# Two transformer layers: sliding-window and differential attention, each with an MLP

A Trainium2 kernel in raw Bass, and a series of changes to it. Each change is traced through the code, then its result is given.

The kernel runs a sliding-window attention layer and a differential attention layer, each followed by an MLP, over 16 meta tokens and 256 sequence tokens. Weights arrive in groups of four units. For each unit the scalar engine writes a rounded half with `split_hi`, the vector engine writes the remainder with `split_lo`, and the tensor engine multiplies both and raises `units_used`, which frees the unit's slot for the next group. At the start `x_turn` transposes the 16 chunks of the input through PSUM banks 4 to 7, interleaved with the first units. The same banks later hold the lambda sums, attention scores and transposed values, so their reuse is ordered by counting semaphores such as `h_ready`, `lam_ready` and `v_out_ready`. The vector engine orders many of its own dependent steps with the `Tally` object `own`.

## The inputs

The reference program's inputs, by name, type and shape:

~~~text
x: float32 [1, 256, 2048]
meta_tokens: float32 [16, 2048]
mix_pre_g: float32 [2, 2048]
mix_post_g: float32 [2, 2048]
ffn_pre_g: float32 [2, 2048]
ffn_post_g: float32 [2, 2048]
swa_w_in: float32 [1, 2048, 3072]
swa_sinks: float32 [1, 32]
swa_w_out: float32 [1, 2048, 2048]
diff_w_in: float32 [1, 2048, 6144]
diff_lam_q1: float32 [1, 128]
diff_lam_k1: float32 [1, 128]
diff_lam_q2: float32 [1, 128]
diff_lam_k2: float32 [1, 128]
diff_subln_g: float32 [1, 256]
diff_w_out: float32 [1, 2048, 2048]
conv_w_pw1: float32 [0, 2048, 4096]
conv_b_pw1: float32 [0, 4096]
conv_w_dw: float32 [0, 31, 2048]
conv_b_dw: float32 [0, 2048]
conv_ln_g: float32 [0, 2048]
conv_ln_b: float32 [0, 2048]
conv_w_pw2: float32 [0, 2048, 2048]
conv_b_pw2: float32 [0, 2048]
mla_w_in: float32 [0, 2048, 1088]
mla_q_norm_g: float32 [0, 512]
mla_kv_norm_g: float32 [0, 512]
mla_w_uq: float32 [0, 512, 3072]
mla_w_ukv: float32 [0, 512, 4096]
mla_w_out: float32 [0, 2048, 2048]
ffn_w1: float32 [2, 2048, 8192]
ffn_w2: float32 [2, 8192, 2048]
~~~

## The kernel

This version passes the check below. Parts that the changes do not touch are left out, as marked.

~~~python
from contextlib import ExitStack, contextmanager
import math
import numpy as np
import concourse.bass as bass
from concourse import mybir
from concourse.alu_op_type import AluOpType as ALU
F32 = mybir.dt.float32
F32R = mybir.dt.float32r
ACT = mybir.ActivationFunctionType
AX = mybir.AxisListType
P = 128
D = 2048
SEQ = 256
META = 16
L = META + SEQ
KC = D // P
D_FF = 4 * D
NORM_EPS = 1e-6
LN_EPS = 1e-5
CHUNK = 64
NQ = SEQ // CHUNK
UNITS = 4
UK = KC // UNITS
GW = 256
GT = GW // P
SWA_DH = 64
SWA_KV = 8
SWA_PAIRS = SWA_KV // 2
KV_GROUPS = 2 * SWA_KV * SWA_DH // GW
META_PAD = 32
SWA_WIN = 2 * CHUNK
SWA_KEYS = META + SWA_WIN
DIFF_HEADS = 8
PANEL = D // GW
BLOCKS = D_FF // D
G_SWA = 0
G_SWA_Q = G_SWA + KV_GROUPS
G_WOUT0 = G_SWA_Q + PANEL
G_FFN0 = G_WOUT0 + PANEL
G_DIFF = G_FFN0 + 2 * PANEL * BLOCKS
G_WOUT1 = G_DIFF + 3 * DIFF_HEADS
G_FFN1 = G_WOUT1 + PANEL
GROUPS = G_FFN1 + 2 * PANEL * BLOCKS
LAMBDA_INIT = 0.8 - 0.6 * math.exp(-0.3)
GAIN_LOADS = 4
SMALL_LOADS = 4 + 1 + 1
MIX_PRE, MIX_POST, FFN_PRE, FFN_POST = range(4)
ATT0, ATT1, AUX, STAT = 4, 5, 6, 7
SWA_N = [META + CHUNK] + [SWA_KEYS] * 3
SWA_OFF = [0, 80, 224, 368]
DIFF_N = [META + CHUNK * (c + 1) for c in range(NQ)]
DIFF_BANK = [ATT0, ATT1, ATT1, ATT0]
DIFF_OFF = [0, 0, DIFF_N[1], DIFF_N[0]]
DIFF_PAD = [META + P, META + P, META + 2 * P, META + 2 * P]
DIFF_AT = [0, 144, 288, 560]
DIFF_P = 832
H_BLOCKS = [(0, 1), (1, 2)] + [(c, c + 2) for c in range(2, KC, 2)]
Y_STEPS = PANEL + 1
BY_CHUNK = [(g, s) for s in range(UNITS) for g in range(2)]
LATE_LAST = [(g, s) for g in range(2) for s in range(UNITS - 1)] + [(0, UNITS - 1), (1, UNITS - 1)]
FIRST_DONE = 6
SPLITS = {3: [3], 7: [4], 11: [5, 6], 15: [7]}
FIRST_SPLITS = {5: [0], 7: [1], 9: [2], 11: [3], 13: [4], 15: [5, 6, 7]}
def column(which, layer, c):
    return which * 2 * KC + layer * KC + c
class Tally:
    def __init__(self, eng, sem):
        self.eng, self.sem, self.value, self.marks = eng, sem, 0, 0
    def mark(self, instruction):
        instruction.then_inc(self.sem, 1)
        self.value = self.value + 1
        self.marks += 1
    def wait(self):
        self.eng.wait_ge(self.sem, self.value)
    @contextmanager
    def turns(self, i, count, per):
        before, marks = self.value, self.marks
        self.value = before + i * per
# ... lines 79 to 81 left out
def trunk(nc, a, out):
    ctx = ExitStack()
    with ctx:
        def sb(name, shape, dt=F32):
            return ctx.enter_context(nc.sbuf_tensor(name, shape, dt))
        def sem(name):
            return ctx.enter_context(nc.semaphore(name))
        ps = ctx.enter_context(nc.psum_tensor("ps", [P, 8, 512], F32))
# ... lines 90 to 159 left out
        def v_tiles(j):
            return (relu, sq)[j // 2][:, j % 2, :]
        v_first = sq_sum[:, :, :].rearrange("p m t -> p (m t)")[:, 0:SWA_PAIRS * P]
        meta_rows = [pt_win[0:META, :, :].rearrange("p t k -> p (t k)"), kv[0:META, 0:D // 2]]
        def swa_o(t, e):
            return ps[0:SWA_DH, ATT0 + t, :].rearrange("p (c e r) -> p c e r", c=NQ, e=2)[:, :, e, :]
        def swa_z(z, e, tile):
            return z[CHUNK * e:CHUNK * (e + 1), tile, META:L].rearrange("p o (c r) -> p (o c) r", c=NQ)
        def meta_o(e):
            return ps[0:SWA_DH, STAT, 2 * P:3 * P].rearrange("p (g e t r) -> p g e t r", g=2, e=2, t=2)[:, :, e, :, :]
        def meta_z(z, e, tiles):
            return z[CHUNK * e:CHUNK * (e + 1), tiles, 0:META].rearrange("p (g t) r -> p g t r", g=2)
# ... lines 172 to 262 left out
        X = slice(META, L)
        A = slice(0, L)
# ... lines 265 to 271 left out
            def load(G, src):
                for s in range(UNITS):
                    load_unit(UNITS * G + s, src, s)
# ... lines 275 to 290 left out
            def swa_cols(col):
                return swa_in[:, :, bass.ds(col, GW)]
# ... lines 293 to 313 left out
            def diff_cols(part, hd):
                return diff_in[:, :, bass.ds(part * D + hd * GW, GW)]
# ... lines 316 to 330 left out
        def _(pool):
# ... lines 332 to 348 left out
            def h_sum(B):
                pool.wait_ge(h_sq_ready, KC * B + 2)
                pool.tensor_tensor(pre_sum[:, :], y[:, 0, :], y[:, 1, :], ALU.add).then_inc(summed, 1)
                for c in range(2, KC):
                    pool.wait_ge(h_sq_ready, KC * B + c + 1)
                    pool.wait_ge(summed, (KC - 1) * B + c - 1)
                    pool.tensor_tensor(pre_sum[:, :], pre_sum[:, :], y[:, c, :], ALU.add).then_inc(summed, 1)
                pool.wait_ge(summed, (KC - 1) * (B + 1))
                pool.sem_inc(pre_sum_ready, 1)
# ... lines 358 to 378 left out
        def _(pe):
# ... lines 380 to 390 left out
            def unit(u, slot, G, s, parity, hi, lo, tok, ready=None):
# ... lines 392 to 406 left out
                last.then_inc(units_used, 1)
            def group(G, parity, hi, lo, tok, ready=None, at=None):
                for s in range(UNITS):
                    unit(UNITS * G + s, s, G, s, parity, hi, lo, tok, ready)
                    for work in (at or {}).get(s, ()):
                        work()
            def two_groups(G, order, hi, lo, tok, ready, at=None):
                for i, (g, s) in enumerate(order):
                    unit(UNITS * G + i, i % UNITS, G + g, s, g, hi, lo, tok, ready)
                    for work in (at or {}).get(i, ()):
                        work()
            def x_chunk(B):
                return lambda c: pe.wait_ge(x_ready, KC * B + c + 1)
            def pre_stat_sum(B, n=L):
                pe.wait_ge(pre_sum_ready, B + 1)
                pe.matmul(ps[:, STAT, 0:n], ones[:, :], pre_sum[:, L - n:L], start=True,
                          stop=True).then_inc(pre_stat, 1)
# ... lines 424 to 436 left out
            pe.wait_ge(gains_in, 16 * GAIN_LOADS)
            pe.transpose(ps[:, 0, 0:P], gain_rows[:, :], ident[:, :]).then_inc(cols_done, 1)
            def x_turn(chunks):
                for c in chunks:
                    half, c_half = c // (KC // 2), c % (KC // 2)
                    if c_half == 0:
                        pe.wait_ge(rows_in[half], 16 * 3)
                    if c >= 4:
                        pe.wait_ge(h_ready, c - 3)
                    b = 4 + c % 4
                    pe.transpose(ps[:, b, 0:META], meta_rows[half][:, P * c_half:P * (c_half + 1)],
                                 ident[0:META, 0:META])
                    for r in range(2):
                        last = pe.transpose(ps[:, b, META + P * r:META + P * (r + 1)],
                                            rows[:, r, P * c:P * (c + 1)], ident[:, :])
                    last.then_inc(turned, 1)
            def lambda_turn():
                pe.wait_ge(small_in, 16 * SMALL_LOADS)
                pe.wait_ge(h_ready, KC)
                pe.transpose(ps[:, ATT1, 0:6], lam_rows[:, :], ident[0:6, 0:6]).then_inc(cols_done, 1)
            def lambda_sums():
                pe.wait_ge(cols_ready, 3)
                pe.wait_ge(h_ready, KC)
                pe.matmul(ps[:, ATT0, 0:2], ones[:, :], lam_prod[:, :], start=True, stop=True).then_inc(cols_done, 1)
            x_turn(range(0, 10))
            def v_turn(j):
                pe.wait_ge(v_out_ready, j // 2 + 1)
                src = v_tiles(j)
                for w in range(3):
                    t0 = META + CHUNK * w
                    pe.transpose(ps[:, ATT0 + j, P * w:P * (w + 1)], src[:, t0:t0 + P], ident[:, :])
                last = pe.transpose(ps[:, ATT0 + j, 3 * P:4 * P], v_first[:, P * j:P * (j + 1)], ident[:, :])
                last.then_inc(v_turned, 1)
            def swa_scores(j, g):
                pe.wait_ge(q_ready, 2 * j + g + 1)
                n = 4 * j + 2 * g
                if not isinstance(n, int) or n > 0:
                    pe.wait_ge(o_ready, n)
                k0 = (2 * j + g) * L
                for t in range(2):
                    for c in range(NQ):
# ... lines 478 to 480 left out
                        for at, nk in keys:
                            last = pe.matmul(ps[:, ATT0 + t, col:col + nk], qc, k_all[:, bass.ds(k0 + at, nk)],
                                             start=True, stop=True)
                            col += nk
# ... lines 485 to 490 left out
            def swa_turn(n):
                for t in range(2):
                    pe.wait_ge(pn_ready, n + t + 1)
                    for c in range(NQ):
                        last = pe.transpose(ps[:, ATT0 + t, P * c:P * (c + 1)], p_win[:, t, c, META:], ident[:, :])
                    last.then_inc(pt_done, 1)
                for t in range(2):
                    last = pe.transpose(ps[:, AUX, P * t:P * (t + 1)], p_keys[:, t].rearrange("p c k -> p (c k)"),
                                        ident[:, :])
                last.then_inc(pk_done, 1)
            def swa_values(j, g):
                n = 4 * j + 2 * g
                pe.wait_ge(pair_v_ready, 2 * (j + 1))
                pe.wait_ge(pt_keys_ready, 2 * j + g + 1)
                for t in range(2):
                    pe.wait_ge(pt_win_ready, n + t + 1)
                    pe.sem_inc(begun, 1)
                    for c in range(NQ):
                        cols = slice(P * c, P * (c + 1))
                        o = ps[0:SWA_DH, ATT0 + t, cols]
                        dv = slice(SWA_DH * g, SWA_DH * (g + 1))
                        pe.matmul(o, vz[:, c, dv], pt_keys[:, t, :],
                                  start=True, stop=False)
                        win = slice(P * max(c - 1, 0) + SWA_DH * g, P * max(c - 1, 0) + SWA_DH * (g + 1))
                        last = pe.matmul(o, vw[:, win], pt_win[:, t, cols], start=False, stop=True)
                    last.then_inc(pv_done, 1)
            def meta_turn(j):
                pe.wait_ge(mpn_ready, j + 1)
                pe.transpose(ps[0:META, STAT, P:2 * P], p_meta[:, :], ident[:, :]).then_inc(mpt_done, 1)
            def meta_values(j):
                pe.wait_ge(mpt_ready, j + 1)
                pe.sem_inc(begun, 1)
                for g in range(2):
                    last = pe.matmul(ps[0:SWA_DH, STAT, 2 * P + CHUNK * g:2 * P + CHUNK * (g + 1)],
                                     vz[:, 0, SWA_DH * g:SWA_DH * (g + 1)],
                                     pt_mq[:, CHUNK * g:CHUNK * (g + 1)], start=True, stop=True)
                last.then_inc(mpv_done, 1)
            def first(j):
                return {0: [lambda: swa_scores(j, 0)], 2: [lambda: swa_turn(4 * j)],
                        3: [lambda: swa_values(j, 0)]}
            def second(j):
                return {0: [lambda: swa_scores(j, 1), lambda: meta_scores(j)],
                        2: [lambda: swa_turn(4 * j + 2), lambda: meta_turn(j)],
                        3: [lambda: swa_values(j, 1), lambda: meta_values(j)]}
            two_groups(G_SWA, BY_CHUNK, x_hi, x_lo, A, x_chunk(0), {
                0: [lambda: x_turn(range(10, 12))], 1: [lambda: x_turn(range(12, 16))],
                6: [lambda: pre_stat_sum(0)], 7: [lambda_turn]})
            group(G_SWA + 2, 0, x_hi, x_lo, A, at={0: [lambda_sums]})
            group(G_SWA + 3, 1, x_hi, x_lo, A, at={1: [lambda: v_turn(0)], 2: [lambda: v_turn(1)]})
            group(G_SWA_Q, 0, x_hi, x_lo, A, at={1: [lambda: v_turn(2)], 2: [lambda: v_turn(3)]})
            pe.wait_ge(v_ready, SWA_PAIRS)
            group(G_SWA_Q + 1, 1, x_hi, x_lo, A, at=first(0))
            with pe.Fori(1, SWA_PAIRS) as j:
                group(G_SWA_Q + 2 * j, 0, x_hi, x_lo, A, at=second(j - 1))
                group(G_SWA_Q + 2 * j + 1, 1, x_hi, x_lo, A, at=first(j))
            def panel(G, hi, lo, tok, ready=None, order=None, at=None):
                if order:
                    two_groups(G, order, hi, lo, tok, ready, at)
                else:
                    group(G, 0, hi, lo, tok, ready)
                    group(G + 1, 1, hi, lo, tok)
                with pe.Fori(1, PANEL // 2 - 1) as i:
                    group(G + 2 * i, 0, hi, lo, tok)
                    group(G + 2 * i + 1, 1, hi, lo, tok)
                group(G + PANEL - 2, 0, hi, lo, tok)
            def mlp(G, layer, tok, B, p):
                n = tok.stop - tok.start
                def z_chunk(b):
                    z0 = PANEL * (BLOCKS * layer + b)
                    return lambda c: pe.wait_ge(z_ready, z0 + c // GT + 1) if c % GT == 0 else None
                def blocks(b, ready=None, order=None, at=None):
                    G1 = G + 2 * PANEL * b
                    panel(G1, x_hi, x_lo, tok, ready, order, at)
                    group(G1 + PANEL - 1, 1, x_hi, x_lo, tok)
                    panel(G1 + PANEL, z_hi, z_lo, tok, z_chunk(b))
# ... lines 566 to 578 left out
            def z_parts(c):
                pe.wait_ge(o_ready, c + 1)
                pe.wait_ge(mo_ready, c // 4 + 1)
# ... lines 582 to 638 left out
            def head(hd, o, at=None):
                G = G_DIFF + 2 + 3 * hd
# ... lines 641 to 649 left out
            def diff_z(c):
                pe.wait_ge(do_ready, c // 2 + 1)
# ... lines 652 to 665 left out
        def _(act):
            own = Tally(act, sca)
            def split_hi(G, s):
                act.wait_ge(landed[s], 16 * (G + 1))
                if not isinstance(G, int) or G > 0:
                    act.wait_ge(units_used, UNITS * (G - 1) + s + 1)
                act.activation(w_hi[:, s], raw[:, s], ACT.Copy).then_inc(hi_ready, 1)
            def slot(G, at=None, following=UNITS):
                for s in range(UNITS):
                    if s < following:
                        split_hi(G + 1, s)
                    for work in (at or {}).get(s, ()):
                        work()
            def two_slots(G, at):
                slot(G, at)
                slot(G + 1, {i - UNITS: work for i, work in at.items()})
            def x_split(B, c, gain):
                act.wait_ge(h_ready, KC * B + c + 1)
                act.activation(x_hi[:, c, :], h[:, c, :], ACT.Copy,
                               scale=gains[:, gain + c:gain + c + 1]).then_inc(x_hi_ready, 1)
            def operand(B, G, gain):
                for c in range(KC):
                    x_split(B, c, gain)
                    h_square(c)
                    for u in (SPLITS if B else FIRST_SPLITS).get(c, ()):
                        split_hi(G + u // UNITS, u % UNITS)
            def use_table(func):
                act.activation(table[:, 0:1], table[:, 1:2], func)
            def h_square(c):
                act.activation(y[:, c, :], h[:, c, :], ACT.Square).then_inc(h_sq_ready, 1)
            def pre_root(B, n=L):
                act.wait_ge(pre_stat, B + 1)
                act.activation(std[:, L - n:L], ps[:, STAT, 0:n], ACT.Sqrt, bias=eps_norm,
                               scale=1.0 / D).then_inc(pre_std, 1)
            eps_norm = eps[:, 0:1]
            eps_ln = eps[:, 1:2]
            for i, name in enumerate(("mix_pre_g", "mix_post_g", "ffn_pre_g", "ffn_post_g")):
                act.dma_start(gain_rows[2 * KC * i:2 * KC * (i + 1), :],
                              a[name].rearrange("l (c p) -> (l c) p", p=P)).then_inc(gains_in, 16)
            act.wait_ge(eps_ready, 3)
            use_table(ACT.Sqrt)
            act.wait_ge(cols_ready, 1)
            operand(0, G_SWA, column(MIX_PRE, 0, 0))
            def swa_exp(n):
                for t in range(2):
                    act.wait_ge(neg_ready, n + t + 1)
                    for c in range(NQ):
                        act.activation(p_win[:, t, c, 0:SWA_N[c]],
                                       ps[:, ATT0 + t, SWA_OFF[c]:SWA_OFF[c] + SWA_N[c]], ACT.Exp,
                                       bias=neg[:, t, c:c + 1], scale=SWA_DH ** -0.5,
                                       accum_out=total[:, t, c:c + 1])
                    act.activation(e_sink[:, t, :], neg[:, t, :], ACT.Exp,
                                   bias=sink_at(n, t)).then_inc(p_ready, 1)
            def sink_at(n, t):
                return sink[:, bass.ds(n + t, 1)]
            def meta_exp(j):
                act.wait_ge(mneg_ready, j + 1)
                for g in range(2):
                    half = slice(CHUNK * g, CHUNK * (g + 1))
                    act.activation(p_meta[half, :], ps[half, STAT, META * g:META * (g + 1)], ACT.Exp,
                                   bias=mq[half, 2:3], scale=SWA_DH ** -0.5, accum_out=mq[half, 3:4])
                act.activation(mq[:, 4:5], mq[:, 2:3], ACT.Exp,
                               bias=sink_meta[:, bass.ds(j, 1)]).then_inc(mp_ready, 1)
            def swa_pt_keys(i):
                act.wait_ge(pk_done, i + 1)
                act.activation(pt_keys[:, :, :], ps[:, AUX, 0:2 * P].rearrange("p (t r) -> p t r", t=2),
                               ACT.Copy).then_inc(pt_keys_ready, 1)
            def swa_o_hi(n):
                for t in range(2):
                    act.wait_ge(pv_done, n + t + 1)
                    for e in range(2):
                        last = act.activation(swa_z(z_hi, e, bass.ds(n + t, 1)), swa_o(t, e), ACT.Copy)
                    last.then_inc(o_hi_ready, 1)
            def meta_o_hi(j):
                act.wait_ge(mpv_done, j + 1)
                for e in range(2):
                    last = act.activation(meta_z(z_hi, e, bass.ds(4 * j, 4)), meta_o(e), ACT.Copy)
                last.then_inc(mo_hi_ready, 1)
            def first(j):
                n = 4 * j
                return {0: [lambda: swa_exp(n)], 2: [lambda: swa_pt_keys(2 * j)], 3: [lambda: swa_o_hi(n)]}
            def second(j):
                n = 4 * j + 2
                return {0: [lambda: swa_exp(n), lambda: meta_exp(j)], 2: [lambda: swa_pt_keys(2 * j + 1)],
                        3: [lambda: swa_o_hi(n), lambda: meta_o_hi(j)]}
            slot(G_SWA + 1, {0: [lambda: pre_root(0), lambda: use_table(ACT.Exp)]})
            act.wait_ge(cols_done, 3)
            act.activation(lam_exp[:, :], ps[:, ATT0, 0:2], ACT.Exp).then_inc(lam_ready, 1)
            act.wait_ge(sinks_ready, 1)
            slot(G_SWA + 2)
            slot(G_SWA + 3)
            slot(G_SWA_Q)
            slot(G_SWA_Q + 1, first(0))
            with act.Fori(1, SWA_PAIRS) as j:
                slot(G_SWA_Q + 2 * j, second(j - 1))
                slot(G_SWA_Q + 2 * j + 1, first(j))
            def y_square(p, i, gain):
                act.wait_ge(y_ready, Y_STEPS * p + i + 1)
                act.activation(sq[:, :, :], y[:, bass.ds(GT * i, GT), :], ACT.Square).then_inc(y_sq_ready, 1)
                act.wait_ge(y_sq_ready, Y_STEPS * p + i + 1)
                for m in range(GT):
                    y_gain(bass.ds(GT * i + m, 1), bass.ds(gain + GT * i + m, 1))
            def y_gain(chunk, at):
                act.activation(y[:, chunk, :], y[:, chunk, :], ACT.Copy, scale=gains[:, at]).then_inc(y_gained, 1)
            def final_panel(G, p, gain, following=UNITS - 1, at=None):
                if at is not None:
                    two_slots(G, {**at, FIRST_DONE + 1: [lambda: y_square(p, 0, gain)]})
                    y_square(p, 1, gain)
# ... lines 774 to 778 left out
                for m in range(GT):
                    act.wait_ge(y_ready, Y_STEPS * p + PANEL + m)
                    act.activation(sq[:, m, :], y[:, KC - GT + m, :], ACT.Square).then_inc(y_sq_ready, 1)
                act.wait_ge(y_sq_ready, Y_STEPS * (p + 1))
                for m in range(GT):
# ... lines 784 to 790 left out
            def mlp(G, layer, p, B, n, gain, following=UNITS - 1):
                def hidden(b, i):
                    act.wait_ge(relu_ready, PANEL * (BLOCKS * layer + b) + i + 1)
                    own.mark(act.activation(sq[:, :, :], relu[:, :, :], ACT.Square))
                    own.wait()
                    act.activation(z_hi[:, bass.ds(GT * i, GT), :], sq[:, :, :], ACT.Copy).then_inc(z_hi_ready, 1)
                def up(b, i0=0):
# ... lines 798 to 812 left out
            def boundary(B, G, p, gain):
                post_root(p, A if p < 2 else X)
                operand(B, G, gain)
# ... lines 816 to 832 left out
            def diff_square(hd):
                act.wait_ge(dpv_done, hd + 1)
                act.activation(o_sq, ps[:, STAT, :].rearrange("p (f t) -> p f t", f=2),
                               ACT.Square).then_inc(o_sq_ready, 1)
            def diff_root(hd):
                act.wait_ge(o_stat, hd + 1)
                act.activation(std[:, 0:SEQ], ps[:, ATT0, 0:SEQ], ACT.Sqrt, bias=eps_ln,
                               scale=1.0 / GW).then_inc(o_std, 1)
            def diff_o_hi(hd):
                act.wait_ge(on_ready, hd + 1)
                act.activation(z_hi[:, bass.ds(2 * hd, 2), X], o_norm, ACT.Copy).then_inc(do_hi_ready, 1)
# ... lines 844 to 847 left out
            def head(hd):
                slot(G_DIFF + 2 + 3 * hd)
                slot(G_DIFF + 3 + 3 * hd, first(hd))
                slot(G_DIFF + 4 + 3 * hd, second(hd))
# ... lines 852 to 864 left out
        def _(dve):
            own = Tally(dve, vec)
            def split_lo(G, s):
                dve.wait_ge(hi_ready, UNITS * G + s + 1)
                dve.tensor_tensor(w_lo[:, s], raw[:, s], w_hi[:, s].bitcast(F32), ALU.subtract).then_inc(lo_ready, 1)
            def slot(G, ended=None, at=None, following=UNITS):
                for s in range(UNITS):
                    if s == UNITS - 1 and ended:
                        group_done(G)
                        ended()
                    if s < following:
                        split_lo(G + 1, s)
                    for work in (at or {}).get(s, ()):
                        work()
# ... lines 879 to 883 left out
            def first_done(G):
                dve.wait_ge(units_used, UNITS * G + FIRST_DONE + 1)
            def group_done(G):
                dve.wait_ge(units_used, UNITS * (G + 1))
            def scaled(out_, pair, tok):
                n = tok.stop - tok.start
                return dve.tensor_tensor(out_, ps[:, 2 * pair:2 * pair + 2, 0:n],
                                         rstd[:, tok].unsqueeze(1).broadcast_to([P, 2, n]), ALU.mult)
            def x_lo_split(B, c, gain):
                dve.wait_ge(x_hi_ready, KC * B + c + 1)
                dve.scalar_tensor_tensor(x_lo[:, c, :], h[:, c, :], gains[:, gain + c:gain + c + 1],
                                         x_hi[:, c, :].bitcast(F32), ALU.mult, ALU.subtract).then_inc(x_ready, 1)
            def pre_inverse(B):
                dve.wait_ge(pre_std, B + 1)
                own.mark(dve.reciprocal(rstd[:, :], std[:, :]))
                own.wait()
            dve.memset(eps[:, 0:1], NORM_EPS).then_inc(eps_ready, 1)
            dve.memset(eps[:, 1:2], LN_EPS).then_inc(eps_ready, 1)
            dve.memset(table[:, :], 1.0).then_inc(eps_ready, 1)
            own.mark(dve.memset(map_sign[:, :], 1.0))
            dve.wait_ge(cols_done, 1)
            dve.tensor_copy(gains[:, :], ps[:, 0, 0:P]).then_inc(cols_ready, 1)
            for c in range(KC + 1):
# ... lines 907 to 913 left out
            def sinks():
                dve.wait_ge(cols_done, 2)
                dve.tensor_copy(lam_cols[:, :], ps[:, ATT1, 0:6]).then_inc(cols_ready, 1)
                dve.wait_ge(cols_ready, 2)
                own.mark(dve.tensor_scalar(sub_gain[:, :], lam_cols[:, 4:6], 1.0 - LAMBDA_INIT, None, ALU.mult))
                dve.tensor_tensor(lam_prod[:, :], lam_cols[:, 0:4:2], lam_cols[:, 1:4:2], ALU.mult).then_inc(cols_ready, 1)
                dve.wait_ge(small_in, 16 * SMALL_LOADS)
                for e in range(2):
                    half = slice(CHUNK * e, CHUNK * (e + 1))
                    own.mark(dve.tensor_copy(sink[half, :], sink_rows[half, e:2 * KC:2]))
                dve.wait_ge(consts, 6)
                own.mark(dve.tensor_reduce(chunk_rows[:, :], ident[:, :].rearrange("p (c k) -> p c k", c=NQ)[:, :, 0:META],
                                           AX.X, ALU.add))
                own.mark(dve.tensor_reduce(row_tile[:, :], ident[:, :].rearrange("p (a t b) -> p t a b", a=4, t=2),
                                           AX.XY, ALU.add))
                own.wait()
                for g in range(2):
                    for e in range(2):
                        r = slice(32 * (2 * g + e), 32 * (2 * g + e) + 32)
                        of_tile = [sink_rows[r, 4 * g + 2 * t + e:2 * KC:8] for t in range(2)]
                        own.mark(dve.tensor_scalar(sink_part[r, :], of_tile[0], row_tile[r, 0:1], None, ALU.mult))
                        own.wait()
                        own.mark(dve.scalar_tensor_tensor(sink_meta[r, :], of_tile[1], row_tile[r, 1:2],
                                                          sink_part[r, :], ALU.mult, ALU.add))
                own.wait()
                dve.sem_inc(sinks_ready, 1)
                dve.wait_ge(lam_ready, 1)
                own.mark(dve.scalar_tensor_tensor(map_sign[CHUNK:P, :], lam_exp[CHUNK:P, 1:2], -LAMBDA_INIT,
                                                  lam_exp[CHUNK:P, 0:1], ALU.add, ALU.subtract))
            def k_out(i):
                for g in range(2):
                    src = slice(CHUNK * g, CHUNK * (g + 1))
                    for e in range(2):
                        dst = k_heads[CHUNK * e:CHUNK * (e + 1), 4 * i + g:4 * i + g + 3:2, :]
                        last = dve.tensor_tensor(dst, ps[src, 2 * i:2 * i + 2, 0:L],
                                                 rstd[src, :].unsqueeze(1).broadcast_to([CHUNK, 2, L]), ALU.mult)
                last.then_inc(k_ready, 1)
                free(k_ready, i + 1)
            def v_out(i):
                first_v = v_first.rearrange("p (j c k) -> p j c k", j=SWA_PAIRS, c=NQ)[:, 2 * i:2 * i + 2]
                wide = [P, 2, NQ, META_PAD]
                dve.tensor_tensor(first_v, ps[:, 2 * i:2 * i + 2, 0:META_PAD].unsqueeze(2).broadcast_to(wide),
                                  rstd[:, 0:META_PAD].unsqueeze(1).unsqueeze(1).broadcast_to(wide), ALU.mult)
                scaled((relu, sq)[i][:, :, :], i, A).then_inc(v_out_ready, 1)
                free(v_out_ready, i + 1)
            def free(made, value):
                dve.wait_ge(made, value)
                dve.sem_inc(drained, 1)
            def q_out(i, parity):
                for e in range(2):
                    half = slice(CHUNK * e, CHUNK * (e + 1))
                    src = ps[half, 2 * parity:2 * parity + 2, :]
                    qm = q_meta[half, CHUNK * parity:CHUNK * (parity + 1)].rearrange("p (e t r) -> p t e r", e=2, t=2)
                    dve.tensor_tensor(qm[:, :, e, :], src[:, :, 0:META],
                                      rstd[half, 0:META].unsqueeze(1).broadcast_to([CHUNK, 2, META]), ALU.mult)
                    for t in range(2):
                        last = dve.tensor_tensor(qz[half, t, :, e, :],
                                                 src[:, t, META:L].rearrange("p (c r) -> p c r", c=NQ),
                                                 rstd[half, META:L].rearrange("p (c r) -> p c r", c=NQ), ALU.mult)
                last.then_inc(q_ready, 1)
                free(q_ready, i + 1)
            def v_turn_out(j):
                dve.wait_ge(v_turned, j + 1)
                dve.tensor_copy(v_wins[:, 3 * P * j:3 * P * (j + 1)], ps[:, ATT0 + j, 0:3 * P])
                dve.tensor_copy(v_meta[:, P * j:P * (j + 1)], ps[:, ATT0 + j, 3 * P:4 * P]).then_inc(v_ready, 1)
            def swa_max(n):
                for t in range(2):
# ... lines 981 to 983 left out
                    own.mark(dve.tensor_reduce(mx[:, t, 1:NQ],
                                               ps[:, b, SWA_N[0]:].rearrange("p (c k) -> p c k", k=SWA_KEYS),
                                               AX.X, ALU.max))
                    own.wait()
                    own.mark(dve.tensor_scalar(top[:, t, :], mx[:, t, :], SWA_DH ** -0.5,
                                               sink[:, bass.ds(n + t, 1)], ALU.mult, ALU.max))
                    own.wait()
                    dve.tensor_scalar(neg[:, t, :], top[:, t, :], -1.0, None, ALU.mult).then_inc(neg_ready, 1)
            def meta_max(j):
                dve.wait_ge(ms_done, j + 1)
                for g in range(2):
                    half = slice(CHUNK * g, CHUNK * (g + 1))
                    own.mark(dve.tensor_reduce(mq[half, 0:1], ps[half, STAT, META * g:META * (g + 1)], AX.X, ALU.max))
                own.wait()
                own.mark(dve.tensor_scalar(mq[:, 1:2], mq[:, 0:1], SWA_DH ** -0.5,
                                           sink_meta[:, bass.ds(j, 1)], ALU.mult, ALU.max))
                own.wait()
                dve.tensor_scalar(mq[:, 2:3], mq[:, 1:2], -1.0, None, ALU.mult).then_inc(mneg_ready, 1)
            def swa_norm(n):
                for t in range(2):
                    dve.wait_ge(p_ready, n + t + 1)
                    own.mark(dve.tensor_tensor(denom[:, t, :], total[:, t, :], e_sink[:, t, :], ALU.add))
                    own.wait()
                    own.mark(dve.reciprocal(inv[:, t, :], denom[:, t, :]))
                    own.wait()
                    win = p_win[:, t, :, META:]
                    dve.tensor_tensor(win, win, inv[:, t, :].unsqueeze(2).broadcast_to([P, NQ, SWA_WIN]), ALU.mult)
# ... lines 1011 to 1013 left out
            def meta_norm(j):
                dve.wait_ge(mp_ready, j + 1)
                own.mark(dve.tensor_tensor(mq[:, 5:6], mq[:, 3:4], mq[:, 4:5], ALU.add))
                own.wait()
                own.mark(dve.reciprocal(mq[:, 6:7], mq[:, 5:6]))
                own.wait()
                dve.tensor_scalar(p_meta[:, :], p_meta[:, :], mq[:, 6:7], None, ALU.mult).then_inc(mpn_ready, 1)
            def swa_pt_win(n):
                for t in range(2):
                    dve.wait_ge(pt_done, n + t + 1)
                    dve.tensor_copy(pt_win[:, t, :], ps[:, ATT0 + t, :]).then_inc(pt_win_ready, 1)
            def meta_pt(j):
                dve.wait_ge(mpt_done, j + 1)
                dve.tensor_copy(pt_mq[0:META, :], ps[0:META, STAT, P:2 * P]).then_inc(mpt_ready, 1)
            def swa_o_lo(n):
                for t in range(2):
                    dve.wait_ge(o_hi_ready, n + t + 1)
                    for e in range(2):
                        tile = bass.ds(n + t, 1)
                        last = dve.tensor_tensor(swa_z(z_lo, e, tile), swa_o(t, e), swa_z(z_hi, e, tile).bitcast(F32),
                                                 ALU.subtract)
                    last.then_inc(o_ready, 1)
            def meta_o_lo(j):
                dve.wait_ge(mo_hi_ready, j + 1)
                for e in range(2):
                    tiles = bass.ds(4 * j, 4)
                    last = dve.tensor_tensor(meta_z(z_lo, e, tiles), meta_o(e), meta_z(z_hi, e, tiles).bitcast(F32),
                                             ALU.subtract)
                last.then_inc(mo_ready, 1)
            def first(j):
                n = 4 * j
                return {0: [lambda: swa_max(n), lambda: swa_norm(n)], 2: [lambda: swa_pt_win(n)],
                        3: [lambda: swa_o_lo(n)]}
            def second(j):
                n = 4 * j + 2
                return {0: [lambda: swa_max(n), lambda: meta_max(j), lambda: swa_norm(n), lambda: meta_norm(j)],
                        2: [lambda: swa_pt_win(n), lambda: meta_pt(j)], 3: [lambda: swa_o_lo(n), lambda: meta_o_lo(j)]}
            dve.wait_ge(zeroed, 5)
            slot(G_SWA + 1, lambda: k_out(1),
                 {0: [lambda: pre_inverse(0), lambda: first_done(G_SWA), lambda: k_out(0)]})
            sinks()
            slot(G_SWA + 2, lambda: v_out(0))
            slot(G_SWA + 3, lambda: v_out(1), {1: [lambda: v_turn_out(0)], 2: [lambda: v_turn_out(1)]})
            slot(G_SWA_Q, lambda: q_out(0, 0), {1: [lambda: v_turn_out(2)], 2: [lambda: v_turn_out(3)]})
            slot(G_SWA_Q + 1, lambda: q_out(1, 1), first(0))
            SWA_STEPS = 21
            with dve.Fori(1, SWA_PAIRS) as j, own.turns(j - 1, SWA_PAIRS - 1, SWA_STEPS):
                slot(G_SWA_Q + 2 * j, lambda: q_out(2 * j, 0), second(j - 1))
                slot(G_SWA_Q + 2 * j + 1, lambda: q_out(2 * j + 1, 1), first(j))
            def y_sum(p, i):
                dve.wait_ge(y_sq_ready, Y_STEPS * p + i + 1)
                own.wait()
                own.mark(dve.tensor_tensor(sq_sum[:, :, :], sq_sum[:, :, :], sq[:, :, :], ALU.add))
                own.wait()
                dve.sem_inc(y_sum_ready, 1)
            def tiles_of(i):
                return bass.ds(GT * i, GT)
            def columns(tok):
                return tok.stop - tok.start
            def final_panel(G, p, tok, add, following=UNITS - 1, at=None):
                def y_out(i, parity):
                    dst, src = y[:, tiles_of(i), tok], ps[:, 2 * parity:2 * parity + 2, 0:columns(tok)]
                    if add:
                        dve.tensor_tensor(dst, dst, src, ALU.add).then_inc(y_ready, 1)
                    else:
                        dve.tensor_copy(dst, src).then_inc(y_ready, 1)
# ... lines 1080 to 1091 left out
                def last_tiles():
                    dve.wait_ge(tile_done, p + 1)
                    for m in range(GT):
# ... lines 1095 to 1097 left out
                        if add:
                            dve.tensor_tensor(dst, dst, src, ALU.add).then_inc(y_ready, 1)
                        else:
                            dve.tensor_copy(dst, src).then_inc(y_ready, 1)
# ... lines 1102 to 1104 left out
            def boundary(B, G, p, pre, tok):
                def operand(c0, c1):
                    for c in range(c0, c1):
                        x_lo_split(B, c, pre)
                        for u in SPLITS.get(c, ()):
                            split_lo(G + u // UNITS, u % UNITS)
                dve.wait_ge(post_std, p + 1)
                own.mark(dve.reciprocal(rpost[:, tok], std[:, tok]))
                own.wait()
                n = columns(tok)
                for b, (c0, c1) in enumerate(H_BLOCKS):
                    some = slice(c0, c1)
                    dve.wait_ge(y_gained, KC * p + c1)
                    own.mark(dve.tensor_tensor(y[:, some, tok], y[:, some, tok],
                                               rpost[:, tok].unsqueeze(1).broadcast_to([P, c1 - c0, n]), ALU.mult))
                    if pre is not None and b:
                        operand(*H_BLOCKS[b - 1])
                    own.wait()
                    dve.tensor_tensor(h[:, some, tok], h[:, some, tok], y[:, some, tok],
                                      ALU.add).then_inc(h_ready, c1 - c0)
                if pre is not None:
                    operand(*H_BLOCKS[-1])
            def mlp(G, layer, p, B, tok, following):
# ... lines 1128 to 1133 left out
                def z_split(b, i):
                    dve.wait_ge(z_hi_ready, number(b, i))
                    dve.tensor_tensor(z_lo[:, tiles_of(i), :], sq[:, :, :], z_hi[:, tiles_of(i), :].bitcast(F32),
                                      ALU.subtract).then_inc(z_ready, 1)
                def number(b, i):
                    return PANEL * (BLOCKS * layer + b) + i + 1
# ... lines 1140 to 1144 left out
                def down(b):
                    G2 = G + 2 * PANEL * b + PANEL
                    def y_add(i, parity):
# ... lines 1148 to 1150 left out
                        else:
                            own.mark(dve.tensor_tensor(dst, dst, src, ALU.add))
                        own.wait()
                        dve.sem_inc(drained, 1)
                    with dve.Fori(0, PANEL // 2) as i, own.turns(i, PANEL // 2, 2):
# ... lines 1156 to 1172 left out
            def tiles_out(dst, pair, tok, made, value):
                scaled(dst, pair, tok).then_inc(made, 1)
                free(made, value)
            def dv_out(hd):
                dve.wait_ge(dv_turned, hd + 1)
                dve.tensor_copy(v[:, :, :], ps[:, AUX, :].rearrange("p (r f) -> p r f", r=2))
                dve.tensor_copy(vm[:, :], ps[0:META, ATT1, 0:GW]).then_inc(dv_ready, 1)
            def diff_max(hd):
# ... lines 1181 to 1184 left out
                own.mark(last)
                own.wait()
                dve.tensor_scalar(neg[:, 0, :], mx[:, 0, :], -(P ** -0.5), None, ALU.mult).then_inc(dneg_ready, 1)
            def diff_coef(hd):
                dve.wait_ge(dp_ready, hd + 1)
                own.mark(dve.reciprocal(inv[:, 0, :], total[:, 0, :]))
                own.wait()
                for c in range(NQ):
                    last = dve.tensor_scalar(coef[:, c, :], fold[:, :], inv[:, 0, c:c + 1], map_sign[:, 0:1],
                                             ALU.mult, ALU.mult)
                last.then_inc(coef_ready, 1)
            def diff_pt_win(hd):
                dve.wait_ge(dt_done, hd + 1)
                dve.tensor_copy(pt_win[:, 0, 0:SEQ], ps[:, ATT1, 0:SEQ]).then_inc(dt_win_ready, 1)
            def diff_norm(hd):
                dve.wait_ge(o_std, hd + 1)
                own.mark(dve.reciprocal(o_inv, std[:, 0:SEQ]))
                own.wait()
                for f in range(2):
                    last = dve.scalar_tensor_tensor(o_norm[:, f, :], ps[:, STAT, SEQ * f:SEQ * (f + 1)],
                                                    sub_gain[:, f:f + 1], o_inv, ALU.mult, ALU.mult)
                last.then_inc(on_ready, 1)
            def diff_o_lo(hd):
                dve.wait_ge(do_hi_ready, hd + 1)
                dve.tensor_tensor(z_lo[:, bass.ds(2 * hd, 2), X], o_norm, z_hi[:, bass.ds(2 * hd, 2), X].bitcast(F32),
                                  ALU.subtract).then_inc(do_ready, 1)
            slot(G_DIFF + 1, lambda: tiles_out(k, 1, A, dk_ready, 1),
                 {0: [lambda: pre_inverse(2), lambda: first_done(G_DIFF), lambda: tiles_out(vt, 0, A, dvt_ready, 1)]})
            first = lambda hd: {0: [lambda: diff_max(hd), lambda: diff_coef(hd)], 2: [lambda: diff_pt_win(hd)]}
            second = lambda hd: {0: [lambda: diff_norm(hd), lambda: diff_o_lo(hd)]}
            def head(hd, o, at=None):
                G = G_DIFF + 2 + 3 * hd
# ... lines 1217 to 1219 left out
            DIFF_STEPS = 3
# ... lines 1221 to 1230 left out
INPUTS = ["x", "meta_tokens", "mix_pre_g", "mix_post_g", "ffn_pre_g", "ffn_post_g", "swa_w_in", "swa_sinks",
          "swa_w_out", "diff_w_in", "diff_lam_q1", "diff_lam_k1", "diff_lam_q2", "diff_lam_k2", "diff_subln_g",
          "diff_w_out", "ffn_w1", "ffn_w2"]
def kernel(**inputs):
# ... lines 1235 to 1238 left out
    for name in INPUTS:
        value = np.ascontiguousarray(inputs[name])
        arrays[name] = value
        args[name] = nc.dram_tensor(name, value.shape, mybir.dt.from_np(value.dtype), kind="ExternalInput").ap()
    out = nc.dram_tensor("out", (1, SEQ, D), F32, kind="ExternalOutput").ap()
# ... lines 1244 to 1247 left out
~~~

## The check

Each version is built for the chip and then run in the instruction-level simulator with its race detector on. The run must end, and the outputs must be finite and agree with the reference within bounds. A version can fail by a data race (a PSUM bank conflict among them), a semaphore race, a deadlock, NaN or inf, wrong values, a read of memory that it has not written, or a refusal by the build. The simulator fills memory that was never written with NaN and refuses most reads of bytes that still belong to an earlier tile.

## Change 1, to the kernel above

~~~diff
--- before.py
+++ after.py
@@ -60,7 +60,7 @@
 LATE_LAST = [(g, s) for g in range(2) for s in range(UNITS - 1)] + [(0, UNITS - 1), (1, UNITS - 1)]
 FIRST_DONE = 6
 SPLITS = {3: [3], 7: [4], 11: [5, 6], 15: [7]}
-FIRST_SPLITS = {5: [0], 7: [1], 9: [2], 11: [3], 13: [4], 15: [5, 6, 7]}
+FIRST_SPLITS = {3: [0], 6: [1], 8: [2], 10: [3], 12: [4], 15: [5, 6, 7]}
 def column(which, layer, c):
     return which * 2 * KC + layer * KC + c
 class Tally:
@@ -458,7 +458,7 @@
                 pe.wait_ge(cols_ready, 3)
                 pe.wait_ge(h_ready, KC)
                 pe.matmul(ps[:, ATT0, 0:2], ones[:, :], lam_prod[:, :], start=True, stop=True).then_inc(cols_done, 1)
-            x_turn(range(0, 10))
+            x_turn(range(0, 8))
             def v_turn(j):
                 pe.wait_ge(v_out_ready, j // 2 + 1)
                 src = v_tiles(j)
@@ -533,10 +533,10 @@
                         2: [lambda: swa_turn(4 * j + 2), lambda: meta_turn(j)],
                         3: [lambda: swa_values(j, 1), lambda: meta_values(j)]}
             two_groups(G_SWA, BY_CHUNK, x_hi, x_lo, A, x_chunk(0), {
-                0: [lambda: x_turn(range(10, 12))], 1: [lambda: x_turn(range(12, 16))],
+                0: [lambda: x_turn(range(8, 11))], 1: [lambda: x_turn(range(11, 14))], 2: [lambda: x_turn(range(14, 16))],
                 6: [lambda: pre_stat_sum(0)], 7: [lambda_turn]})
-            group(G_SWA + 2, 0, x_hi, x_lo, A, at={0: [lambda_sums]})
-            group(G_SWA + 3, 1, x_hi, x_lo, A, at={1: [lambda: v_turn(0)], 2: [lambda: v_turn(1)]})
+            group(G_SWA + 2, 0, x_hi, x_lo, A, at={3: [lambda_sums]})
+            group(G_SWA + 3, 1, x_hi, x_lo, A, at={1: [lambda: pe.wait_ge(lam_ready, 1), lambda: v_turn(0)], 2: [lambda: v_turn(1)]})
             group(G_SWA_Q, 0, x_hi, x_lo, A, at={1: [lambda: v_turn(2)], 2: [lambda: v_turn(3)]})
             pe.wait_ge(v_ready, SWA_PAIRS)
             group(G_SWA_Q + 1, 1, x_hi, x_lo, A, at=first(0))
@@ -686,13 +686,17 @@
             def operand(B, G, gain):
                 for c in range(KC):
                     x_split(B, c, gain)
-                    h_square(c)
+                    if B == 0:
+                        h_square(c, c + 1)
+                    for c0, c1 in H_BLOCKS:
+                        if B and c1 == c + 1:
+                            h_square(c0, c1)
                     for u in (SPLITS if B else FIRST_SPLITS).get(c, ()):
                         split_hi(G + u // UNITS, u % UNITS)
             def use_table(func):
                 act.activation(table[:, 0:1], table[:, 1:2], func)
-            def h_square(c):
-                act.activation(y[:, c, :], h[:, c, :], ACT.Square).then_inc(h_sq_ready, 1)
+            def h_square(c0, c1):
+                act.activation(y[:, c0:c1, :], h[:, c0:c1, :], ACT.Square).then_inc(h_sq_ready, c1 - c0)
             def pre_root(B, n=L):
                 act.wait_ge(pre_stat, B + 1)
                 act.activation(std[:, L - n:L], ps[:, STAT, 0:n], ACT.Sqrt, bias=eps_norm,
@@ -749,12 +753,12 @@
                 return {0: [lambda: swa_exp(n), lambda: meta_exp(j)], 2: [lambda: swa_pt_keys(2 * j + 1)],
                         3: [lambda: swa_o_hi(n), lambda: meta_o_hi(j)]}
             slot(G_SWA + 1, {0: [lambda: pre_root(0), lambda: use_table(ACT.Exp)]})
+            slot(G_SWA + 2)
             act.wait_ge(cols_done, 3)
             act.activation(lam_exp[:, :], ps[:, ATT0, 0:2], ACT.Exp).then_inc(lam_ready, 1)
-            act.wait_ge(sinks_ready, 1)
-            slot(G_SWA + 2)
             slot(G_SWA + 3)
             slot(G_SWA_Q)
+            act.wait_ge(sinks_ready, 1)
             slot(G_SWA_Q + 1, first(0))
             with act.Fori(1, SWA_PAIRS) as j:
                 slot(G_SWA_Q + 2 * j, second(j - 1))
@@ -1054,6 +1058,10 @@
             sinks()
             slot(G_SWA + 2, lambda: v_out(0))
             slot(G_SWA + 3, lambda: v_out(1), {1: [lambda: v_turn_out(0)], 2: [lambda: v_turn_out(1)]})
+            dve.wait_ge(lam_ready, 1)
+            own.wait()
+            own.mark(dve.scalar_tensor_tensor(map_sign[CHUNK:P, :], lam_exp[CHUNK:P, 1:2], -LAMBDA_INIT,
+                                              lam_exp[CHUNK:P, 0:1], ALU.add, ALU.subtract))
             slot(G_SWA_Q, lambda: q_out(0, 0), {1: [lambda: v_turn_out(2)], 2: [lambda: v_turn_out(3)]})
             slot(G_SWA_Q + 1, lambda: q_out(1, 1), first(0))
             SWA_STEPS = 21
~~~

The change reschedules the early `x_turn` and `FIRST_SPLITS` steps, squares `h` by `H_BLOCKS` at later boundaries, moves `lambda_sums` and the `lam_exp` activation later, and adds a second `map_sign` update. Two things are to be checked: whether `lam_ready` can be reached while `sinks()` holds the vector engine at its wait for it, and whether each unit's splits need only chunks that `x_turn` has already issued.

In `sinks()` the wait for `lam_ready` comes after `cols_ready` has been taken to 3, and the preceding `slot(G_SWA + 1, ...)` has issued all four `split_lo` calls of group 2 and emptied banks 0 and 1 in `k_out(0)`. The tensor engine can therefore run group 2 alone: `units_used` goes from 8 to 12, and `lambda_sums` at key 3 brings `cols_done` to 3. The scalar engine's `slot(G_SWA + 2)` waits for 9 to 12, then for `cols_done` 3, so `lam_exp` runs and the vector engine is released. The second `map_sign` update rewrites the same value.

Chunks 0 to 7 precede unit 0, whose split sits at chunk 3. Chunks to 10 precede unit 1 (split at 6), to 13 unit 2 (at 8), and all 16 unit 3 (at 10). Splits 4 to 7 wait for `units_used` 1 to 4, counts those four units supply.

The blocked squares add 1, 1 and seven 2s to `h_sq_ready`, the 16 that `h_sum` counts, each behind its block's last `x_split`.

Verdict: it passes the check.

Result: the version passed the check.

## Change 2, on top of change 1

~~~diff
--- before.py
+++ after.py
@@ -753,12 +753,12 @@
                 return {0: [lambda: swa_exp(n), lambda: meta_exp(j)], 2: [lambda: swa_pt_keys(2 * j + 1)],
                         3: [lambda: swa_o_hi(n), lambda: meta_o_hi(j)]}
             slot(G_SWA + 1, {0: [lambda: pre_root(0), lambda: use_table(ACT.Exp)]})
+            act.wait_ge(sinks_ready, 1)
             slot(G_SWA + 2)
+            slot(G_SWA + 3)
             act.wait_ge(cols_done, 3)
             act.activation(lam_exp[:, :], ps[:, ATT0, 0:2], ACT.Exp).then_inc(lam_ready, 1)
-            slot(G_SWA + 3)
             slot(G_SWA_Q)
-            act.wait_ge(sinks_ready, 1)
             slot(G_SWA_Q + 1, first(0))
             with act.Fori(1, SWA_PAIRS) as j:
                 slot(G_SWA_Q + 2 * j, second(j - 1))
@@ -941,9 +941,6 @@
                                                           sink_part[r, :], ALU.mult, ALU.add))
                 own.wait()
                 dve.sem_inc(sinks_ready, 1)
-                dve.wait_ge(lam_ready, 1)
-                own.mark(dve.scalar_tensor_tensor(map_sign[CHUNK:P, :], lam_exp[CHUNK:P, 1:2], -LAMBDA_INIT,
-                                                  lam_exp[CHUNK:P, 0:1], ALU.add, ALU.subtract))
             def k_out(i):
                 for g in range(2):
                     src = slice(CHUNK * g, CHUNK * (g + 1))
~~~

The change moves the `lam_exp` activation behind `slot(G_SWA + 3)`, moves the `sinks_ready` wait earlier, and drops the `lam_ready` wait and `map_sign` update from `sinks()`. Two things are to be checked: whether `map_sign` is still updated after `lam_ready` and before its use, and whether the `split_hi` calls ahead of `lam_exp` need only units the tensor engine finishes before its `lam_ready` wait.

The `map_sign` update that stays is on the vector engine after `slot(G_SWA + 3, ...)`, behind `dve.wait_ge(lam_ready, 1)` and `own.wait()`, and ahead of the differential layer where `diff_coef` reads it. That place is ordered correctly.

`G_SWA` is 0, so `slot(G_SWA + 3)` splits group 4, and `split_hi(4, s)` waits for `units_used` at `UNITS * (G - 1) + s + 1`: 13, 14, 15 and 16. The tensor engine supplies 8 from the first two groups, 4 from group 2, and 2 from units 0 and 1 of group 3, which makes 14. Key 1 of that group then opens with `pe.wait_ge(lam_ready, 1)`, in front of unit 2.

On the scalar engine `split_hi(4, 0)` and `split_hi(4, 1)` pass at 13 and 14. `split_hi(4, 2)` needs 15, the increment of unit 2. Unit 2 is held until `lam_ready` is 1, and the activation that raises `lam_ready` now stands behind the whole slot in the scalar engine's stream. `units_used` stays at 14 and `lam_ready` at 0, so both engines wait for ever.

Verdict: it deadlocks.

Result: the version deadlocked.

~~~text
DeadlockException: Deadlock detected!
simulate(): machine quiescent with 15 timeline(s) still parked — deadlock:
  Core 0: PE waits for ACT, ACT waits for PE.
  The program has branches, so an instruction said to be still to come may never run.
  Core 0: PE is stuck at I-1518 (EventSemaphore, just before kernel.py:467): lam_ready (Sem123) is 0 and must be >= 1. ACT I-13441 (Activation, kernel.p
~~~

## Change 3, on top of change 1

~~~diff
--- before.py
+++ after.py
@@ -533,10 +533,10 @@
                         2: [lambda: swa_turn(4 * j + 2), lambda: meta_turn(j)],
                         3: [lambda: swa_values(j, 1), lambda: meta_values(j)]}
             two_groups(G_SWA, BY_CHUNK, x_hi, x_lo, A, x_chunk(0), {
-                0: [lambda: x_turn(range(8, 11))], 1: [lambda: x_turn(range(11, 14))], 2: [lambda: x_turn(range(14, 16))],
+                0: [lambda: x_turn(range(10, 12))], 1: [lambda: x_turn(range(12, 16))],
                 6: [lambda: pre_stat_sum(0)], 7: [lambda_turn]})
-            group(G_SWA + 2, 0, x_hi, x_lo, A, at={3: [lambda_sums]})
-            group(G_SWA + 3, 1, x_hi, x_lo, A, at={1: [lambda: pe.wait_ge(lam_ready, 1), lambda: v_turn(0)], 2: [lambda: v_turn(1)]})
+            group(G_SWA + 2, 0, x_hi, x_lo, A, at={0: [lambda_sums]})
+            group(G_SWA + 3, 1, x_hi, x_lo, A, at={1: [lambda: v_turn(0)], 2: [lambda: v_turn(1)]})
             group(G_SWA_Q, 0, x_hi, x_lo, A, at={1: [lambda: v_turn(2)], 2: [lambda: v_turn(3)]})
             pe.wait_ge(v_ready, SWA_PAIRS)
             group(G_SWA_Q + 1, 1, x_hi, x_lo, A, at=first(0))
@@ -941,9 +941,6 @@
                                                           sink_part[r, :], ALU.mult, ALU.add))
                 own.wait()
                 dve.sem_inc(sinks_ready, 1)
-                dve.wait_ge(lam_ready, 1)
-                own.mark(dve.scalar_tensor_tensor(map_sign[CHUNK:P, :], lam_exp[CHUNK:P, 1:2], -LAMBDA_INIT,
-                                                  lam_exp[CHUNK:P, 0:1], ALU.add, ALU.subtract))
             def k_out(i):
                 for g in range(2):
                     src = slice(CHUNK * g, CHUNK * (g + 1))
~~~

The change rewrites the `x_turn` ranges in the first `two_groups`, moves `lambda_sums` earlier, and removes the tensor engine's `lam_ready` wait and the `lam_ready` wait and `map_sign` update in `sinks()`. Two things are to be checked: whether the `x_turn` calls together cover all `KC` chunks in order, and whether `lam_exp` has read bank `ATT0` before `v_turn(0)` writes it.

`x_turn(range(0, 8))` still runs first; the new calls add chunks 10 and 11 after unit 0 and 12 to 15 after unit 1. That is 8 + 2 + 4 = 14 chunks, and 8 and 9 are in none of the ranges. `turned` gains one per chunk, so it ends at 14 while `KC` is 16.

`FIRST_SPLITS` puts the splits of units 0 to 4 at chunks 3, 6, 8, 10 and 12, which fourteen chunks can serve. Unit 5's is at chunk 15. To get there the scalar engine must pass `x_split(0, 14)`, which waits for `h_ready` 15, and that needs a fifteenth transposed chunk. The tensor engine has no `x_turn` left after unit 1 and stands at unit 5, wanting a sixth `lo_ready`. All three engines stop.

At the second place, `lam_exp` follows `slot(G_SWA + 2)`, while `v_turn(0)` needs only units 0 and 1 of group 3 and `v_out_ready`, none of them behind `lam_exp`. Bank 4 is therefore unordered, a second fault; but `v_turn(0)` lies beyond unit 5 and is never reached.

Verdict: it deadlocks.

Result: the version deadlocked.

~~~text
DeadlockException: Deadlock detected!
simulate(): machine quiescent with 17 timeline(s) still parked — deadlock:
  core 0 I-1262: parked on SemWait { wait: SyncWait { sync_type: semaphore, id: 113, ant_name: Some("lo_ready"), wait_mode: sem_ge_imm, wait_value: Some(6), wait_reg: None }, receive_overhead_ns: 12 }
  core 0 I-13376: parked on SemWait { wait: SyncWait { sync_type: semaphore, id: 125, ant_name: Some("h_ready"), wait_mode: sem_ge_imm, wait_value: Some(15), wait_reg: None }, receive_overhead_ns: 8 }
  core 0 I-13377: parked on DeviceAcquire { device: Engine { engine: Activation, component: WAIT_STAGE }, role: OTHER, parts: DeviceParts { mask: 65535, mode: 0 } }
  core 0 I-13379: parked on DeviceAcquire { device: Engine { engine: Activation, component: WAIT_STAGE }, role: OTHER, parts: DeviceParts { mask: 65535, mode: 0 } }
[cut]
~~~

## Change 4, on top of change 1

~~~diff
--- before.py
+++ after.py
@@ -941,9 +941,6 @@
                                                           sink_part[r, :], ALU.mult, ALU.add))
                 own.wait()
                 dve.sem_inc(sinks_ready, 1)
-                dve.wait_ge(lam_ready, 1)
-                own.mark(dve.scalar_tensor_tensor(map_sign[CHUNK:P, :], lam_exp[CHUNK:P, 1:2], -LAMBDA_INIT,
-                                                  lam_exp[CHUNK:P, 0:1], ALU.add, ALU.subtract))
             def k_out(i):
                 for g in range(2):
                     src = slice(CHUNK * g, CHUNK * (g + 1))
~~~

The change removes from `sinks()` the `lam_ready` wait and the `map_sign` update, leaving the copies after `slot(G_SWA + 3, ...)`. Two things are to be checked: whether the tensor engine's own `lam_ready` wait keeps `v_turn(0)` off bank `ATT0` until `lam_exp` has read it and can always be met, and whether the remaining `map_sign` update follows `lam_ready` and precedes `diff_coef`.

Key 1 of `group(G_SWA + 3, ...)` runs `pe.wait_ge(lam_ready, 1)` and then `v_turn(0)`, whose transposes write bank `ATT0`. `lam_ready` is attached to the activation that reads `ps[:, ATT0, 0:2]`, and the Trainium skill's page "PSUM — Partial Sum Buffer" states that engine-attached updates fire on completion. The read is over before the write.

The wait can be met. Ahead of `lam_exp` the scalar engine needs `units_used` 9 to 12, all from group 2, and `cols_done` 3. The third `cols_done` is `lambda_sums`, at key 3 of group 2, and it needs `cols_ready` 3, which `sinks()` raises. None of these lies behind the tensor engine's wait in group 3.

After `slot(G_SWA + 3, ...)` the vector engine waits for `lam_ready`, and `own.wait()` covers the marked memset of `map_sign`; only then does it write rows 64 to 127, with a mark of its own. `diff_coef` calls `own.wait()` before it multiplies by `map_sign[:, 0:1]`, and that tally includes the mark. The rows hold the lambda factor when they are read.

Verdict: it passes the check.

Result: the version passed the check.

## Change 5, to the kernel above

~~~diff
--- before.py
+++ after.py
@@ -937,9 +937,6 @@
                                                           sink_part[r, :], ALU.mult, ALU.add))
                 own.wait()
                 dve.sem_inc(sinks_ready, 1)
-                dve.wait_ge(lam_ready, 1)
-                own.mark(dve.scalar_tensor_tensor(map_sign[CHUNK:P, :], lam_exp[CHUNK:P, 1:2], -LAMBDA_INIT,
-                                                  lam_exp[CHUNK:P, 0:1], ALU.add, ALU.subtract))
             def k_out(i):
                 for g in range(2):
                     src = slice(CHUNK * g, CHUNK * (g + 1))
~~~

The change removes the last statements of `sinks()`: the vector engine's `lam_ready` wait and the `map_sign` update made from `lam_exp`. Two things are to be checked: whether bank `ATT0` is still read by the `lam_exp` activation before `v_turn(0)` writes it, and whether `map_sign[CHUNK:P, :]` holds the lambda-dependent factor when `diff_coef` multiplies by it.

The `lam_exp` activation reads `ps[:, ATT0, 0:2]` ahead of `slot(G_SWA + 2)`, which splits group 3. `v_turn(0)` follows units 0 and 1 of group 3, whose weights come through `split_hi(3, 0)` and `split_hi(3, 1)`, then through `split_lo` at `hi_ready` 13 and 14. The scalar engine's queue is strict FIFO by the Trainium skill's page "PSUM — Partial Sum Buffer", so the read of the bank stands ahead of the write. The deleted wait takes away no increment, and the deleted mark takes its count off the tally as well as off the semaphore, so no engine hangs.

`own.mark(dve.memset(map_sign[:, :], 1.0))` sets all 128 rows to 1.0. The deleted statement overwrote rows 64 to 127 with `lam_exp` column 1 minus `LAMBDA_INIT` minus column 0, which is minus lambda, with `LAMBDA_INIT` about 0.356. Those rows now keep 1.0.

`diff_coef` forms `coef` as `fold` times `inv` times `map_sign[:, 0:1]`, for four chunks in each of eight heads. The second softmax map therefore enters with weight plus one where minus lambda belongs: the maps are added, and the outputs are finite but wrong.

Verdict: it gives wrong values.

Result: the version gave wrong values.

~~~text
output 0 (1, 256, 2048): relative error 6.398e-01 (under 2e-2 is asked for); farthest at (0, 136, 344): -49.96202087402344 for -9.44871997833252
~~~
